# Three alternative matmul orders for the gate and up projections of the second feed-forward layer

A Trainium2 kernel in raw Bass, reviewed for correctness before it was run.

## The reference

~~~python
import jax, jax.numpy as jnp
from jax import lax
import numpy as np
D_MODEL = 2048
BATCH = 1
SEQ = 256
DEPTH = 2
HEAD_DIM = 128
N_MIX_HEADS = D_MODEL // HEAD_DIM
N_ATTN_HEADS = 3 * N_MIX_HEADS // 4
N_SGU_GROUPS = N_MIX_HEADS - N_ATTN_HEADS
SGU_GROUP = HEAD_DIM
ATTN_WIDTH = N_ATTN_HEADS * HEAD_DIM
SGU_WIDTH = N_SGU_GROUPS * SGU_GROUP
MIX_IN = 3 * ATTN_WIDTH + 2 * SGU_WIDTH
CHUNK = 128
DILATED_BRANCHES = ((128, 1), (512, 4), (2048, 16))
BRANCH_BLOCK = 128
ROPE_THETA = 500000.0
ROPE_DIM = HEAD_DIM // 4
CONV_WIDTH = 3
D_FF = -(-8 * D_MODEL // (3 * 256)) * 256
N_EVEN = (DEPTH + 1) // 2
N_ODD = DEPTH // 2
EPS = 1e-6
kernel_name = "hybrid_dilated_attn_sgu_shortconv_adaln"
def rmsnorm(x, g):
    xf = x.astype(jnp.float32)
    y = xf * lax.rsqrt(jnp.mean(xf * xf, axis=-1, keepdims=True) + EPS)
    return (y * g.astype(jnp.float32)).astype(x.dtype)
def rope_tables(positions):
    inv_freq = ROPE_THETA ** (-jnp.arange(0, ROPE_DIM, 2, dtype=jnp.float32) / ROPE_DIM)
    ang = positions.astype(jnp.float32)[..., None] * inv_freq
    return jnp.cos(ang)[:, :, None, :], jnp.sin(ang)[:, :, None, :]
def apply_partial_rope(t, cos, sin):
    half = ROPE_DIM // 2
    t1 = t[..., :half].astype(jnp.float32)
    t2 = t[..., half:ROPE_DIM].astype(jnp.float32)
    rot = jnp.concatenate([t1 * cos - t2 * sin, t2 * cos + t1 * sin], axis=-1).astype(t.dtype)
    return jnp.concatenate([rot, t[..., ROPE_DIM:]], axis=-1)
def _dilated_branch(q, k, v, span, dilation):
    b, s, h, d = q.shape
    n = s // dilation
    nb = -(-n // BRANCH_BLOCK)
    pad = nb * BRANCH_BLOCK - n
    def to_sub(t):
        t = t.reshape(b, n, dilation, h, d).transpose(0, 2, 1, 3, 4)
        t = jnp.pad(t, ((0, 0), (0, 0), (0, pad), (0, 0), (0, 0)))
        return t.reshape(b, dilation, nb, BRANCH_BLOCK, h, d)
    def with_prev(t):
        prev = jnp.pad(t, ((0, 0), (0, 0), (1, 0), (0, 0), (0, 0), (0, 0)))[:, :, :nb]
        return jnp.concatenate([prev, t], axis=3)
    qs = to_sub(q)
    kb = with_prev(to_sub(k))
    vb = with_prev(to_sub(v))
    scores = jnp.einsum("brnqhd,brnkhd->brnqhk", qs, kb).astype(jnp.float32) * (d ** -0.5)
    qi = jnp.arange(BRANCH_BLOCK)[:, None]
    kj = jnp.arange(2 * BRANCH_BLOCK)[None, :]
    dist = qi + BRANCH_BLOCK - kj
    band = (dist >= 0) & (dist <= span)
    not_first = jnp.arange(nb)[:, None, None] > 0
    valid = band[None] & (not_first | (kj >= BRANCH_BLOCK)[None])
    scores = jnp.where(valid[None, None, :, :, None, :], scores, -jnp.inf)
    m = jnp.max(scores, axis=-1, keepdims=True)
    p = jnp.exp(scores - m)
    l = jnp.sum(p, axis=-1)
    o = jnp.einsum("brnqhk,brnkhd->brnqhd", p, vb.astype(jnp.float32)) / l[..., None]
    lse = m[..., 0] + jnp.log(l)
    def from_sub(t):
        t = t.reshape(b, dilation, nb * BRANCH_BLOCK, *t.shape[4:])[:, :, :n]
        t = jnp.moveaxis(t, 1, 2)
        return t.reshape(b, s, *t.shape[3:])
    return from_sub(o), from_sub(lse)
def dilated_attention(q, k, v):
    outs, lses = zip(*[_dilated_branch(q, k, v, w // dil, dil) for w, dil in DILATED_BRANCHES])
    alpha = jax.nn.softmax(jnp.stack(lses, axis=-1), axis=-1)
    o = sum(alpha[..., i, None] * outs[i] for i in range(len(outs)))
    return o.astype(q.dtype)
def spatial_gating(u, v, w_s, b_s):
    b, s, _ = u.shape
    shp = (b, s // CHUNK, CHUNK, N_SGU_GROUPS, SGU_GROUP)
    u = jax.nn.gelu(u).reshape(shp)
    v = jax.nn.gelu(v).reshape(shp)
    w = w_s * jnp.tril(jnp.ones((CHUNK, CHUNK), w_s.dtype))
    mixed = jnp.einsum("gts,bnsgc->bntgc", w, v) + b_s.T[:, :, None]
    return (u * mixed).reshape(b, s, SGU_WIDTH)
def attn_sgu_mixer(h, w_in, w_s, b_s, w_out, cos, sin):
    b, s, _ = h.shape
    z = h @ w_in
    q, k, v, u, vg = jnp.split(
        z, [ATTN_WIDTH, 2 * ATTN_WIDTH, 3 * ATTN_WIDTH, 3 * ATTN_WIDTH + SGU_WIDTH], axis=-1)
    hs = (b, s, N_ATTN_HEADS, HEAD_DIM)
    q = apply_partial_rope(q.reshape(hs), cos, sin)
    k = apply_partial_rope(k.reshape(hs), cos, sin)
    attn = dilated_attention(q, k, v.reshape(hs)).reshape(b, s, ATTN_WIDTH)
    sgu = spatial_gating(u, vg, w_s, b_s)
    return jnp.concatenate([attn, sgu], axis=-1) @ w_out
def short_conv_mixer(h, w_in, conv_w, w_out):
    gb, gc, hx = jnp.split(h @ w_in, 3, axis=-1)
    y = gc * hx
    s = y.shape[1]
    y_pad = jnp.pad(y, ((0, 0), (CONV_WIDTH - 1, 0), (0, 0)))
    conv = sum(conv_w[j] * y_pad[:, j:j + s] for j in range(CONV_WIDTH))
    return (gb * conv) @ w_out
def swiglu(h, w_gate, w_up, w_down):
    return (jax.nn.silu(h @ w_gate) * (h @ w_up)) @ w_down
def setup_inputs(seed: int = 0) -> dict:
    key = jax.random.key(seed)
    ks = jax.random.split(key, 20)
    nrm = jax.random.normal
    f32 = jnp.float32
    d = D_MODEL
    x = nrm(ks[0], (BATCH, SEQ, d), f32)
    c = nrm(ks[1], (BATCH, d), f32)
    positions = (jnp.arange(SEQ, dtype=jnp.int32)[None, :]
                 + jax.random.randint(ks[2], (BATCH, 1), 0, 4096, dtype=jnp.int32))
    ada_w = nrm(ks[3], (DEPTH, d, 6 * d), f32) * (0.5 * d ** -0.5)
    ada_b = nrm(ks[4], (DEPTH, 6 * d), f32) * 0.02
    norm_mix = 1.0 + 0.02 * nrm(ks[5], (DEPTH, d), f32)
    norm_ffn = 1.0 + 0.02 * nrm(ks[6], (DEPTH, d), f32)
    ab_w_in = nrm(ks[7], (N_EVEN, d, MIX_IN), f32) * d ** -0.5
    sgu_w = nrm(ks[8], (N_EVEN, N_SGU_GROUPS, CHUNK, CHUNK), f32) * CHUNK ** -0.5
    sgu_b = 1.0 + 0.1 * nrm(ks[9], (N_EVEN, N_SGU_GROUPS, CHUNK), f32)
    ab_w_out = nrm(ks[10], (N_EVEN, ATTN_WIDTH + SGU_WIDTH, d), f32) * (ATTN_WIDTH + SGU_WIDTH) ** -0.5
    conv_w_in = nrm(ks[11], (N_ODD, d, 3 * d), f32) * d ** -0.5
    conv_w = nrm(ks[12], (N_ODD, CONV_WIDTH, d), f32) * CONV_WIDTH ** -0.5
    conv_w_out = nrm(ks[13], (N_ODD, d, d), f32) * d ** -0.5
    ffn_w_gate = nrm(ks[14], (DEPTH, d, D_FF), f32) * d ** -0.5
    ffn_w_up = nrm(ks[15], (DEPTH, d, D_FF), f32) * d ** -0.5
    ffn_w_down = nrm(ks[16], (DEPTH, D_FF, d), f32) * D_FF ** -0.5
    final_norm = 1.0 + 0.02 * nrm(ks[17], (d,), f32)
    return {"x": x, "c": c, "positions": positions, "ada_w": ada_w, "ada_b": ada_b,
            "norm_mix": norm_mix, "norm_ffn": norm_ffn, "ab_w_in": ab_w_in,
            "sgu_w": sgu_w, "sgu_b": sgu_b, "ab_w_out": ab_w_out,
            "conv_w_in": conv_w_in, "conv_w": conv_w, "conv_w_out": conv_w_out,
            "ffn_w_gate": ffn_w_gate, "ffn_w_up": ffn_w_up, "ffn_w_down": ffn_w_down,
            "final_norm": final_norm}
def reference(x, c, positions, ada_w, ada_b, norm_mix, norm_ffn, ab_w_in, sgu_w, sgu_b,
              ab_w_out, conv_w_in, conv_w, conv_w_out, ffn_w_gate, ffn_w_up, ffn_w_down,
              final_norm):
    cos, sin = rope_tables(positions)
    c_act = jax.nn.silu(c)
    for layer in range(DEPTH):
        mod = (c_act @ ada_w[layer] + ada_b[layer])[:, None, :]
        sh_m, sc_m, g_m, sh_f, sc_f, g_f = jnp.split(mod, 6, axis=-1)
        h = rmsnorm(x, norm_mix[layer]) * (1 + sc_m) + sh_m
        i = layer // 2
        if layer % 2 == 0:
            mix = attn_sgu_mixer(h, ab_w_in[i], sgu_w[i], sgu_b[i], ab_w_out[i], cos, sin)
        else:
            mix = short_conv_mixer(h, conv_w_in[i], conv_w[i], conv_w_out[i])
        x = x + g_m * mix
        h = rmsnorm(x, norm_ffn[layer]) * (1 + sc_f) + sh_f
        x = x + g_f * swiglu(h, ffn_w_gate[layer], ffn_w_up[layer], ffn_w_down[layer])
    return rmsnorm(x, final_norm)
_drawn_inputs = setup_inputs
def setup_inputs(seed=0):
    import zlib
    import numpy as np
    out = dict(_drawn_inputs(seed))
    spreads = {}
    factors = {'norm_mix': 4.439, 'norm_ffn': 6.395, 'sgu_b': 4.6, 'final_norm': 2.832}
    for name, (base, spread) in spreads.items():
        noise = np.random.default_rng([zlib.crc32(name.encode()), seed]).standard_normal(out[name].shape)
        drawn = base * np.exp(spread * noise) if base else spread * noise
        out[name] = __import__('jax').numpy.asarray(drawn.astype(out[name].dtype))
    for name, factor in factors.items():
        out[name] = (out[name] * factor).astype(out[name].dtype)
    return out
~~~

## The kernel before

This version passed the check below.

Parts that the change does not touch are left out, as marked.

~~~python
from contextlib import ExitStack
import numpy as np
import concourse.bass as bass
from concourse import mybir
F32 = mybir.dt.float32
F32R = mybir.dt.float32r
I32 = mybir.dt.int32
ALU = mybir.AluOpType
ACT = mybir.ActivationFunctionType
AX_X = mybir.AxisListType.X
P = 128
D = 2048
S = 256
KT = D // P
HEADS = 12
GROUPS = 4
D_FF = 5632
COLS = 512
SCALE = float(P) ** -0.5
EPS = 1e-6
ROPE_DIM = 32
HALF = ROPE_DIM // 2
ROPE_THETA = 500000.0
MASKED = -1e30
BRANCHES = ((128, 1), (512, 4), (2048, 16))
HALF_PI = float(np.pi / 2)
SIN_MAX = 3.1415925
TWO_PI_A = 6.28125
TWO_PI_B = round((2 * np.pi - TWO_PI_A) * 2**19) / 2**19
TWO_PI_C = 2 * np.pi - TWO_PI_A - TWO_PI_B
ROUND = 12582912.0
RAW = 8
HIGH = 6
ADA_SLOTS = 6
ADA_COLS = 1024
SH_M, SC_M, G_M, SH_F, SC_F, G_F = range(6)
U_IN, U_OUT, U_F0, U_CI, U_CO, U_F1, U_END = 0, 44, 60, 192, 240, 256, 388
PIECES = 2 * U_END
Q, K, V, SG_U, SG_V = (0, 1, 2), (3, 4, 5), (6, 7, 8), 9, 10
IN_ORDER = (0, 3, 6, 1, 4, 7, 2, 5, 8, 10, 9)
EARLY = 8
VISITS = ([(c, (0,)) for c in IN_ORDER]
          + [(c, (k,)) for k in (1, 2, 3) for c in IN_ORDER[:EARLY]]
          + [(c, (1, 2, 3)) for c in IN_ORDER[EARLY:]])
IN_UNITS = [(v, c, k) for v, (c, ks) in enumerate(VISITS) for k in ks]
LAST = {c: v for v, (c, ks) in enumerate(VISITS)}
UNIT_OF = {v: max(u for u, x in enumerate(IN_UNITS) if x[0] == v) for v in range(len(VISITS))}
VISIT_AT = {u: v for v, u in UNIT_OF.items()}
BEFORE = {v: w for v, (c, ks) in enumerate(VISITS) for w in range(v) if VISITS[w][0] == c}
SEEDED = [v for v in BEFORE if len(VISITS[v][1]) == 1]
KEPT = {c: n for n, c in enumerate((0, 3, 1, 4, 2, 5, 9, 10))}
FIRST_OF = {k: min(u for u, x in enumerate(IN_UNITS) if x[2] == k) for k in range(4)}
G_OUT = len(VISITS)
CHUNKS = 11
HALVES = (range(0, 6), range(6, 11))
FEED_UNITS = 12 * CHUNKS
F_VISITED = 4
F_UNITS = [(k, c, w) for k in range(4) for c in range(F_VISITED) for w in range(2)]
GROUP_UNITS = ([len(ks) for c, ks in VISITS] + 4 * [4] + len(F_UNITS) * [1] + (12 - 2 * F_VISITED) * [4] + 4 * [6]
               + 10 * [4] + 4 * [5] + 16 * [4] + 12 * [4] + 4 * [6] + 10 * [4] + 4 * [5])
G_F0 = G_OUT + 4
SEEDED += [G_F0 + n for n in range(2 * F_VISITED, len(F_UNITS))]
G_CI = G_F0 + 30 + 6 * F_VISITED
G_CO, G_F1 = G_CI + 12, G_CI + 16
GROUP_END = [sum(GROUP_UNITS[:g + 1]) - 1 for g in range(len(GROUP_UNITS))]
OUT_UNITS = ([(n, k) for k in (0, 1, 3, 2) for n in range(2)]
             + [(n, k) for n in range(2, 4) for k in range(4)])
OUT_LAST = {n: u for u, (n, k) in enumerate(OUT_UNITS)}
GROUP_END[G_OUT:G_OUT + 4] = [U_OUT + OUT_LAST[n] for n in range(4)]
GROUP_END[G_CI], GROUP_END[G_F1] = U_CI + 6, U_F1 + 6
CLOSING = {2 * u + 1: g for g, u in enumerate(GROUP_END)}
USED_TO = [0]
for _v in range(PIECES):
    USED_TO.append(USED_TO[-1] + (_v not in CLOSING))
def visited(f, c):
    return f == 0 and c < F_VISITED
def gate_group(f, c):
    if f:
        return G_F1 + 2 * c + (4 if c >= 6 else 0)
    if c < F_VISITED:
        return G_F0 + 6 * F_VISITED + 2 * c
    return G_F0 + 6 * F_VISITED + 2 * c + (4 if c >= 6 else 0)
def chunk_frames(f, half):
    at = [{}, {}, {}]
    for i, c in enumerate(half):
        first = 6 * F_VISITED + 2 * c
        gate = 6 if f and c == 0 else 8 * i + 3
        for d, n in zip(at, (first, first + 1, first + 3) if visited(f, c) else (gate, 8 * i + 7, 8 * i + 9)):
            d[n] = c
    return at
ADA = ([(0, SH_M, q) for q in range(4)] + [(0, G_M, n) for n in range(2)]
       + [(0, SH_F, q) for q in range(4)] + [(0, G_F, n) for n in range(2)]
       + [(1, w, n) for w in (SC_M, SH_M, SC_F, G_M, SH_F, G_F) for n in range(2)])
QUARTERS = 4
QUARTER_OF = {j: (k, q) for k, w in ((0, SH_M), (1, SH_F)) for q in range(4) for j in (ADA.index((0, w, q)),)}
GATES = ((0, G_M), (0, G_F), (1, G_M), (1, G_F))
OPS = [(j, k) for j in range(len(ADA)) for k in range(KT)]
ANGLES_AT, TRIG_AT = 3, 5
REDUCE_AT = {9: 1, 17: 2, 25: 3}
def is_row(j):
    return ADA[j][1] in (G_M, G_F)
def halves(j):
    return 1 if j in QUARTER_OF else 2
def cols_done(layer, which, n):
    j = ADA.index((layer, which, n))
    return COLS_BEFORE[j, halves(j) - 1] + 1
def rows_done(layer, which, n):
    return ROWS_BEFORE[ADA.index((layer, which, n)), 1] + 1
def norm_mod(k, layer, which, q):
    return cols_done(layer, which, q // 2 if k > 1 else q)
def norm_gain(k, q):
    return 8 + 2 * (k - 2) + q // 2 + 1 if k > 1 else 4 * k + q + 1
ADA_PACE = ((-1, KT), (8, 32), (16, 48), (24, 64), (33, 80), (42, 93), (50, 108), (U_F0 - 1, 124), (U_F0 + 19, 160), (U_F0 + 42, 192), (U_F1 + 14, 384), (U_END, 384))
def ada_to(u):
    for (u0, a0), (u1, a1) in zip(ADA_PACE, ADA_PACE[1:]):
        if u <= u1:
            return a0 + (a1 - a0) * (max(u, u0) - u0) // (u1 - u0)
SCORE_UNIT = (32, 33, 34, 35, 36, 37, 39, 40, 41, 42, 43, 44)
U_SG = 45
SCORE_AT = {u: n for n, u in enumerate(SCORE_UNIT)}
QK_TURNS = ((30, 0, 0, 0), (31, 0, 1, 0), (32, 0, 0, 1), (33, 0, 1, 1), (34, 1, 0, 0), (35, 1, 1, 0),
            (36, 1, 0, 1), (37, 1, 1, 1), (38, 2, 0, 0), (39, 2, 1, 0), (40, 2, 0, 1), (41, 2, 1, 1))
QK_TURNS = tuple(sorted(QK_TURNS))
QK_AT = {u: [b for b, q in enumerate(QK_TURNS) if q[0] == u] for u in range(U_SG + 2)}
QK_INDEX = {q[1:]: b for b, q in enumerate(QK_TURNS)}
BOUNDARY = [u + d for u in (U_F0, U_CI, U_F1) for d in (-2, -1, 0, 1)]
ADA_REDUCE = {}
for j in range(QUARTERS, len(ADA)):
    u = next(u for u in range(U_END) if ada_to(u) > OPS.index((j, KT - 1))) + 2
    free = [v for v in range(u, U_END) if v - 4 not in SCORE_UNIT and v not in BOUNDARY and not (is_row(j) and v - 4 in BOUNDARY)]
    ADA_REDUCE[j] = tuple(free[:halves(j)])
F_TURNS = {max(ADA_REDUCE[j][0], U_F0 + q + 1): q for j, (k, q) in QUARTER_OF.items() if k and q}
ADA_AT = {u: [(j, n) for j, at in ADA_REDUCE.items() for n, v in enumerate(at) if v == u] for u in range(U_END)}
REDUCED = [(q, 0) for q in range(QUARTERS)] + [r for u in range(U_END) for r in ADA_AT[u]]
RED_INDEX = {r: n for n, r in enumerate(REDUCED)}
ROWS_BEFORE = {r: sum(is_row(j) for j, n in REDUCED[:i]) for i, r in enumerate(REDUCED)}
COLS_BEFORE = {r: i - ROWS_BEFORE[r] for i, r in enumerate(REDUCED)}
RES = ([(G_OUT + n, n, t, n == 3) for n in range(4) for t in range(2)]
       + [(gate_group(0, 5) + 2 + n, n, t, False) for n in range(4) for t in range(2)]
       + [(gate_group(0, 10) + 2 + n, n, t, n == 3) for n in range(4) for t in range(2)]
       + [(G_CO + n, n, t, n == 3) for n in range(4) for t in range(2)]
       + [(gate_group(1, 5) + 2 + n, n, t, False) for n in range(4) for t in range(2)]
       + [(gate_group(1, 10) + 2 + n, n, t, n == 3) for n in range(4) for t in range(2)])
RES_GATE = ((0, G_M), (0, G_F), (0, G_F), (1, G_M), (1, G_F), (1, G_F))
R_OUT, R_F0, R_CO, R_F1 = 0, 8, 24, 32
BY_VE = [sum(r[3] for r in RES[:i]) for i in range(len(RES) + 1)]
BY_POOL = [i - BY_VE[i] for i in range(len(RES) + 1)]
NORM_RES = (None, R_OUT, R_F0 + 8, R_CO, R_F1 + 8)
NORM_OF = {r: k for k in range(1, 5) for r in range(NORM_RES[k], NORM_RES[k] + 8)}
SCALED_VE = [(k, i) for k in (1, 2, 3) for i in (0, 1)]
SCALED_SA = [(k, i) for k in range(4) for i in range(8) if (k, i) not in SCALED_VE]
TURN_BANKS = ((4, 5, 6), (4, 5, 6), (4, 5, 6), (4, 5, 6))
TURNS = 5 * [[(t, q) for q in range(4) for t in range(2)]]
# ... lines 154 to 156 left out
def heads_by(u):
    return sum(v + 4 <= u for v in SCORE_UNIT)
def acc_bank(g, t):
    return 2 * (g % 2) + t
def mod_column(layer, which, n):
    return 6 * KT * layer + KT * which + n
def decoder_kernel(nc, x_in, c_col, pos, ada_w, ada_b, g_mix, g_ffn, w_in, sgu_w, sgu_b, w_out,
                   conv_in, conv_w, conv_out, ff_gate, ff_up, ff_down, g_fin, freq_in, ident_in,
                   mask_in, out):
    with ExitStack() as ctx:
        def sb(name, shape, dt=F32):
            return ctx.enter_context(nc.sbuf_tensor(name, shape, dt))
        def sems(names):
            return [ctx.enter_context(nc.semaphore(n)) for n in names.split()]
        ARENA = 68
        sb("arena", [P, ARENA * 256])
        base = nc.sbuf_base - ARENA * 1024
        def at(name, kb, shape, dt=F32):
            return nc.alloc_sbuf_tensor_at(name, [P, *shape], dt, offset=base + kb * 1024)
        xns = [at("xn0", 52, [3, COLS])] + 4 * [at("xn", 0, [3, COLS])]
        hfs = [at("hf0", 58, [3, COLS])] + 4 * [at("hf", 6, [3, COLS])]
        kept = at("kept", 0, [len(KEPT), 2, COLS])
        mixed = at("mixed", 0, [KT, 2 * S], F32R)
        vtok = at("vtok", 32, [2, HEADS * P])
        mask = at("mask", 44, [3 * P])
        wst = at("wst", 46, [GROUPS, P])
        qkT = at("qkT", 52, [2, 4, S])
        prob = at("prob", 60, [2, 3 * P])
        probT = at("probT", 63, [2, 3 * P])
        ra = at("ra", 66, [2, 4, ROPE_DIM])
        rb = at("rb", 67, [2, 4, ROPE_DIM])
        gated = at("gated", 52, [2, COLS])
        gc = at("gc", 32, [2, COLS])
        yt = at("yt", 36, [2, COLS])
        gb = at("gb", 40, [2, COLS])
        taps = at("taps", 44, [4, S])
        convd = at("convd", 48, [4, S])
        silu = at("silu", 0, [2, COLS])
        prod = at("prod", 4, [2, COLS])
        fkept = at("fkept", 44, [6, 2, COLS])
        fkept3 = at("fkept3", 12, [2, 2, COLS])
        gfin = at("gfin", 12, [D])
        act = at("act", 20, [24, 2 * S], F32R)
        x = sb("x", [P, 2, D])
        h = sb("h", [P, KT, 2 * S], F32R)
        final = nc.alloc_sbuf_tensor_at("final", [P, 8, COLS], F32, offset=nc.sbuf_base - KT * 2 * S * 4)
        raw = sb("raw", [P, RAW, 2, COLS])
        wlo = nc.alloc_sbuf_tensor_at("wlo", [P, RAW, 2, COLS], F32R, offset=nc.sbuf_base - RAW * 2 * COLS * 4)
        whi = [sb(f"whi{s}", [P, 2, COLS], F32R) for s in range(HIGH)]
        ada = sb("ada", [P, ADA_SLOTS, ADA_COLS])
        acc = sb("acc", [P, 2, ADA_COLS])
# ... lines 208 to 234 left out
        ps = ctx.enter_context(nc.psum_tensor("ps", [P, 8, COLS], F32))
        Q_BANK, S_BANK, P_BANK, O_BANK, ADA_BANK = 4, 5, 6, 7, 7
# ... lines 237 to 261 left out
        N_CONST = 10
        def consumed(engine, v):
            if v in CLOSING:
                engine.wait_ge(acc_done[1], CLOSING[v] + 1)
            else:
                engine.wait_ge(piece_used, USED_TO[v + 1])
        def summed(engine, a):
            j, k = OPS[a]
# ... lines 270 to 292 left out
        def freed(engine, g, t):
            engine.wait_ge(acc_free[acc_bank(g, t)], g // 2 + 1)
        def rows(w):
            return w.rearrange("(t p) n -> p t n", p=P)
# ... lines 297 to 339 left out
        def _(sp):
            where = weight_pieces()
            def load_piece(v):
                if v >= RAW:
                    consumed(sp, v - RAW)
                sp.dma_start(raw[:, v % RAW], next(where)).then_inc(raw_loaded[v % RAW], 16)
            def load_ada(a):
                j, k = OPS[a]
# ... lines 348 to 354 left out
                else:
                    col = D * which + ADA_COLS * n
                    src = w[:, col:col + ADA_COLS]
                sp.dma_start(to, src).then_inc(ada_loaded[a % ADA_SLOTS], 16)
            sp.dma_start(cact[:, :], c_col).then_inc(c_loaded, 16)
            for a in range(ADA_SLOTS):
# ... lines 361 to 383 left out
        def _(pool):
            def rope(i, kind):
# ... lines 386 to 390 left out
                cs, sn = (v[:, :, :].unsqueeze(2).to_broadcast([P, 2, 4, ROPE_DIM]) for v in (cosf, sinf))
                nc.gpsimd.tensor_tensor(ra[:, :, :, :], zz, cs, ALU.mult).then_inc(rope_step, 1)
                nc.gpsimd.tensor_tensor(rb[:, :, :, 0:HALF], z[:, :, :, HALF:ROPE_DIM], sn[:, :, :, 0:HALF], ALU.mult)\
                    .then_inc(rope_step, 1)
# ... lines 395 to 422 left out
        def _(sa):
            def hi_piece(v):
                if v >= HIGH:
                    consumed(sa, v - HIGH)
                sa.wait_ge(raw_loaded[v % RAW], 16 * (v // RAW + 1))
                nc.scalar.activation(whi[v % HIGH][:, :, :], raw[:, v % RAW], ACT.Copy).then_inc(hi_ready, 1)
            def hi_next(u, half):
                if half:
# ... lines 431 to 448 left out
            def evict(dst, g, t, func=ACT.Copy):
                sa.wait_ge(acc_done[t], g + 1)
                nc.scalar.activation(dst, ps[:, acc_bank(g, t), :], func).then_inc(acc_free[acc_bank(g, t)], 1)
            def seed(src, g, t, before):
                freed(sa, before, t)
                freed(sa, g - 2, t)
                nc.scalar.activation(ps[:, acc_bank(g, t), :], src, ACT.Copy).then_inc(seeded, 1)
            def square_of(s, n, t):
                if s:
# ... lines 458 to 733 left out
        def _(ve):
            def lo_piece(v):
                ve.wait_ge(hi_ready, v + 1)
                nc.vector.tensor_tensor(wlo[:, v % RAW], raw[:, v % RAW], whi[v % HIGH][:, :, :].bitcast(F32),
                                        ALU.subtract).then_inc(lo_ready, 1)
            def lo_next(u, half):
                if half:
# ... lines 741 to 743 left out
            def ada_op(a):
# ... lines 745 to 747 left out
                if k == 0 and j >= 2:
                    ve.wait_ge(red_done, RED_INDEX[j - 2, halves(j - 2) - 1] + 1)
                if k == 0 and is_row(j):
                    col = mod_column(layer, which, 8 * n)
# ... lines 752 to 757 left out
                if k == 0 and not is_row(j):
                    nc.vector.tensor_scalar(to, src, c, None, ALU.mult).then_inc(ada_step, 1)
                else:
                    if k:
# ... lines 762 to 774 left out
            def keep_cols(j):
                ve.wait_ge(red_done, RED_INDEX[j, 0] + 1)
                of = ps[:, ADA_BANK, COLS - 8:COLS].rearrange("p (w f) -> p w f", w=2)
                nc.vector.tensor_tensor(columns_of(mod, j), of, columns_of(adab, j), ALU.add).then_inc(mod_done, 1)
            def keep_turned(j, n):
                ve.wait_ge(red_done, RED_INDEX[j, n] + 1)
# ... lines 781 to 793 left out
            def quarter_gain(j):
# ... lines 795 to 797 left out
                nc.vector.scalar_tensor_tensor(out=gsc[:, 4 * q:4 * q + 4], in0=mod[:, col:col + 4], scalar=1.0,
                                               in1=gain[:, 2 * k, 4 * q:4 * q + 4], op0=ALU.add, op1=ALU.mult)\
                    .then_inc(gsc_ready, 1)
            def scale_gain(layer, sc, n, of):
                ve.wait_ge(mod_done, cols_done(layer, sc, n))
                col = mod_column(layer, sc, 8 * n)
# ... lines 804 to 812 left out
            def norm_lo(k, i):
# ... lines 814 to 816 left out
                if k:
                    scaled(ve, k, i)
                    nc.vector.tensor_copy(hi, src).then_inc(h_hi, 1)
                ve.wait_ge(h_hi, 8 * k + i + 1)
                nc.vector.tensor_tensor(h[:, 4 * q:4 * q + 4, S + P * t:S + P * t + P], src, hi.bitcast(F32),
                                        ALU.subtract).then_inc(h_ready, 1)
            def norm_scaled(k, i, layer, sh):
# ... lines 824 to 827 left out
                for m in range(4):
                    f = 4 * q + m
                    col = mod_column(layer, sh, f)
                    nc.vector.tensor_scalar(hfs[k][:, i % 3, P * m:P * m + P],
                                            ps[:, TURN_BANKS[k][i % len(TURN_BANKS[k])], P * m:P * m + P],
                                            gsc[:, f:f + 1], mod[:, col:col + 1], ALU.mult, ALU.add).then_inc(hf_ve, 1)
            def norm(k, layer, sh, of, u):
                scale_gain(layer, sh + 1, 0, of)
                scale_gain(layer, sh + 1, 1, of)
# ... lines 837 to 862 left out
            def residual(r):
                g, n, t, on_ve = RES[r]
                layer, which = RES_GATE[r // 8]
                ve.wait_ge(acc_done[t], g + 1)
                ve.wait_ge(row_done, rows_done(layer, which, n // 2))
                if r >= 2 and RES[r - 2][3]:
# ... lines 869 to 871 left out
                nc.vector.tensor_tensor(tmp[:, r % 2, :], ps[:, acc_bank(g, t), :], grow[:, COLS * n:COLS * n + COLS],
                                        ALU.mult).then_inc(acc_free[acc_bank(g, t)], 1)
                if on_ve:
                    freed(ve, g, t)
# ... lines 876 to 895 left out
            def feed(f, u0):
                u = u0
                for half in HALVES:
                    nd, nu = len(half), 8 * len(half)
                    silu_at, prod_at, turn_at = chunk_frames(f, half)
                    for n in range(nu + 4 * nd):
                        if u0 + (2 if f else 0) <= u + n < u0 + FEED_UNITS - 2:
                            lo_next(u + n, 0)
                            if n in prod_at:
                                c = prod_at[n]
                                g = gate_group(f, c) + 1
                                for t in range(2):
                                    e = 2 * (CHUNKS * f + c) + t
                                    freed(ve, g - 1, t)
                                    if e >= 2:
                                        ve.wait_ge(act_turned, e - 1)
                                    ve.wait_ge(acc_done[t], g + 1)
                                    nc.vector.tensor_tensor(prod[:, t, :], ps[:, acc_bank(g, t), :], silu[:, t, :],
                                                            ALU.mult).then_inc(acc_free[acc_bank(g, t)], 1)
                            if n >= nu and (n - nu) % nd == nd - 1:
                                r = (R_F0, R_F1)[f] + (8 if half[0] else 0) + 2 * ((n - nu) // nd)
# ... lines 917 to 942 left out
            def add_visit(v):
                for t in range(2):
                    of = kept_of(VISITS[v][0], t)
                    ve.wait_ge(acc_done[t], v + 1)
                    freed(ve, BEFORE[v], t)
                    nc.vector.tensor_tensor(of, ps[:, acc_bank(v, t), :], of, ALU.add).then_inc(acc_free[acc_bank(v, t)], 1)
            def angle(n, ins):
                ins.then_inc(ang_step, 1)
                ve.wait_ge(ang_step, n)
            def angles():
# ... lines 953 to 982 left out
            for n in range(U_SG + 2):
                m = SCORE_AT.get(n - 1)
                if m is not None:
                    ve.wait_ge(e_done, 2 * m + 2)
                    nc.vector.reciprocal(rden[:, m, :], den[:, m, :]).then_inc(rden_done, 1)
                m = SCORE_AT.get(n)
                if m is not None:
                    ve.wait_ge(sc_done, m + 1)
                    if m >= 2:
# ... lines 992 to 999 left out
                lo_next(n, 0)
                if VISIT_AT.get(n) in BEFORE and VISIT_AT[n] not in SEEDED:
                    add_visit(VISIT_AT[n])
                lo_next(n, 1)
# ... lines 1004 to 1009 left out
                if n == U_SG:
                    ve.wait_ge(gelu_ready, 2)
                    for t in range(2):
                        ve.wait_ge(mix_done, t + 1)
                        for g in range(GROUPS):
                            cols = slice(P * g, P * g + P)
                            nc.vector.scalar_tensor_tensor(out=gated[:, t, cols], in0=ps[:, S_BANK - t, cols],
                                                           scalar=sgub[:, g:g + 1], in1=kept[:, KEPT[SG_U], t, cols],
# ... lines 1018 to 1043 left out
            for n in range(2, 51):
# ... lines 1045 to 1047 left out
                if i < 4 and step == 7:
                    for t in range(2):
                        ve.wait_ge(acc_done[t], g + 1)
                        freed(ve, g - 1, t)
                        if i:
                            ve.wait_ge(y_turned, 2 * i)
                        nc.vector.tensor_tensor(yt[:, t, :], ps[:, acc_bank(g, t), :], gc[:, t, :], ALU.mult)\
                            .then_inc(acc_free[acc_bank(g, t)], 1)
                lo_next(u, 1)
                if n in (2, 4):
# ... lines 1058 to 1086 left out
                ada_ops(u)
            for n in range(3, 14):
                lo_next(U_CO + n, 0)
                if n % 4 == 3:
                    residual(R_CO + 2 * (n // 4))
                    residual(R_CO + 2 * (n // 4) + 1)
                lo_next(U_CO + n, 1)
                keep_mod(U_CO + n)
                ada_ops(U_CO + n)
            norm(3, 1, SH_F, 3, U_F1)
            feed(1, U_F1)
            ve.wait_ge(gfin_loaded, 16)
            ve.wait_ge(x_pool, BY_POOL[NORM_RES[4] + 6])
            ve.wait_ge(act_ready, 4 * CHUNKS)
            for i in range(6):
                t, n = i // 3, i % 3
                nc.vector.tensor_tensor(final[:, 4 * t + n, :], x[:, t, COLS * n:COLS * n + COLS],
                                        gfin[:, COLS * n:COLS * n + COLS], ALU.mult).then_inc(gained, 1)
            def store(t, n):
                to, r = final[:, 4 * t + n, :], rstd[:, t:t + 1]
                if n < 3:
                    ve.wait_ge(gained, 3 * t + n + 1)
                    nc.vector.tensor_scalar(to, to, r, None, ALU.mult).then_inc(out_ready, 1)
                else:
                    nc.vector.scalar_tensor_tensor(out=to, in0=x[:, t, COLS * n:COLS * n + COLS], scalar=r,
                                                   in1=gfin[:, COLS * n:COLS * n + COLS], op0=ALU.mult, op1=ALU.mult)\
                        .then_inc(out_ready, 1)
            residual(NORM_RES[4] + 6)
            mean(4, 0)
            inverse(4, 0)
            ve.wait_ge(rstd_ready, 9)
            for n in (3, 0, 1, 2):
                store(0, n)
            residual(NORM_RES[4] + 7)
            mean(4, 1)
            inverse(4, 1)
            ve.wait_ge(rstd_ready, 10)
            store(1, 2)
            store(1, 3)
        @block.tensor
        def _(pe):
            def half_unit(u, g, t, first, last, of, k0, half):
                v = 2 * u + half
                on = g in SEEDED
                to = ps[:, acc_bank(g, t), :]
                if t == 0:
                    pe.wait_ge(lo_ready, v + 1)
                for k in range(2):
                    high = of[:, k0 + 2 * half + k, P * t:P * t + P]
                    low = of[:, k0 + 2 * half + k, S + P * t:S + P * t + P]
                    begin = first and half == 0 and k == 0
                    end = last and half == 1 and k == 1
                    nc.tensor.matmul(to, high, whi[v % HIGH][:, k, :], start=begin, stop=False, skip_group_check=on)
                    nc.tensor.matmul(to, high, wlo[:, v % RAW, k, :], start=False, stop=False, skip_group_check=on)
                    ins = nc.tensor.matmul(to, low, whi[v % HIGH][:, k, :], start=False, stop=end, skip_group_check=on)
                if last and half == 1:
                    ins.then_inc(acc_done[t], 1)
                elif t == 1:
                    ins.then_inc(piece_used, 1)
            def begin(g, t):
                if g in SEEDED:
                    pe.wait_ge(seeded, 2 * SEEDED.index(g) + t + 1)
                elif g >= 2:
                    freed(pe, g - 2, t)
            def unit(u, g, n, nu, of, ready=None, value=None, k0=None):
                by_tokens = ((0, 0), (1, 0), (0, 1), (1, 1))
                by_pieces = ((0, 0), (0, 1), (1, 0), (1, 1))
                for half, t in by_tokens if n == nu - 1 else by_pieces:
                        if n == 0 and half == 0:
                            begin(g, t)
                        if ready is not None and half == 0:
                            pe.wait_ge(ready, value(t))
                        half_unit(u, g, t, n == 0 and g not in SEEDED, n == nu - 1, of, 4 * n if k0 is None else k0, half)
            def tokens_unit(u, g, t, n, nu, of, k0=None, between=None):
                if n == 0:
                    begin(g, t)
                for half in range(2):
                    half_unit(u, g, t, n == 0, n == nu - 1, of, 4 * n if k0 is None else k0, half)
                    if half == 0 and between is not None:
                        norm_turn(*between)
            def last_units(u, g, nu, of, k=None):
                for t in range(2):
                    for d in range(2):
                        tokens_unit(u + d, g, t, nu - 2 + d, nu, of, None, (k, 0) if k and t and d else None)
            def ready_sums(j, n):
                summed(pe, OPS.index((j, KT - 1)))
                if COLS_BEFORE[j, n]:
                    pe.wait_ge(mod_done, COLS_BEFORE[j, n])
                if ROWS_BEFORE[j, n]:
                    pe.wait_ge(row_done, ROWS_BEFORE[j, n])
                return acc[:, j % 2, :]
            def reduce_cols(j):
                pe.wait_ge(ones_ready, 1)
                sums = ready_sums(j, 0)
                for n in range(8):
                    ins = nc.tensor.matmul(ps[:, ADA_BANK, COLS - 8 + n:COLS - 7 + n], sums[:, P * n:P * n + P],
                                           ones_r[:, 0:1].bitcast(F32), start=True, stop=True)
                ins.then_inc(red_done, 1)
            def turn_cols(j, n):
                sums = ready_sums(j, n)
                for m in range(4):
                    col = COLS * n + P * m
                    ins = turn(ps[:, ADA_BANK, P * m:P * m + P], sums[:, col:col + P])
                ins.then_inc(red_done, 1)
            def reduce_row(j, n):
                ready_sums(j, n)
                pe.wait_ge(ones_ready, 1)
                pe.wait_ge(row_lo, ROWS_BEFORE[j, n] + 1)
                nc.tensor.matmul(ps[:, ADA_BANK, :], ones_r[:, :], grow_high[:, row_columns(j, n)], start=True, stop=False)
                nc.tensor.matmul(ps[:, ADA_BANK, :], ones_r[:, :], acc_low[:, j % 2, COLS * n:COLS * n + COLS],
                                 start=False, stop=True).then_inc(red_done, 1)
            def reduce_ada(u):
                for j, n in ADA_AT[u]:
                    if heads_by(u):
                        pe.wait_ge(o_ready, min(HEADS, heads_by(u)))
                    if is_row(j):
                        reduce_row(j, n)
                    elif j in QUARTER_OF:
                        reduce_cols(j)
                    else:
                        turn_cols(j, n)
            def turn(to, src):
                return nc.tensor.transpose(to, src, ident[:, :])
            def norm_turn(k, i):
                pe.wait_ge(xn_ready, 8 * k + i + 1)
                banks = TURN_BANKS[k]
                if i >= len(banks):
                    scaled(pe, k, i - len(banks))
                for m in range(4):
                    ins = turn(ps[:, banks[i % len(banks)], P * m:P * m + P], xns[k][:, i % 3, P * m:P * m + P])
                ins.then_inc(turned, 1)
            def norm_units(k, u, g):
                pe.wait_ge(h_ready, 8 * k + 1)
# ... lines 1220 to 1231 left out
            def feed(f, u0):
                u = u0
                for half in HALVES:
                    nd, nu = len(half), 8 * len(half)
                    silu_at, prod_at, turn_at = chunk_frames(f, half)
                    for n in range(nu + 4 * nd):
                        if f == 0 and u == u0 and n < 8 * F_VISITED:
                            k, c, w = F_UNITS[n]
                            if n == 0:
# ... lines 1241 to 1245 left out
                                tokens_unit(u0 + 1, G_F0 + 1, 1, 0, 1, h)
                            elif n > 1:
                                unit(u0 + n, G_F0 + n, 0, 1, h, h_ready, lambda t: 8 + 2 * k + t + 1, 4 * k)
                        elif u + n >= u0 + 8:
                            if n < nu:
                                unit(u + n, gate_group(f, half[n // 8]) + n % 8 // 4, n % 4, 4, h)
                            else:
                                m = n - nu
                                g = gate_group(f, half[-1]) + 2 + m // nd
                                if half[0] and n >= nu + 4 * nd - 2:
                                    if n == nu + 4 * nd - 2:
                                        last_units(u + n, g, nd, act, None if f else 2)
                                elif m < nd:
                                    unit(u + n, g, m, nd, act, act_ready,
                                         lambda t: 2 * (CHUNKS * f + half[m]) + t + 1)
                                else:
                                    unit(u + n, g, m % nd, nd, act)
                        if f == 0 or u + n >= u0 + 8:
# ... lines 1264 to 1266 left out
                            if n in turn_at:
                                c = turn_at[n]
                                for t in range(2):
                                    e = 2 * (CHUNKS * f + c) + t
                                    freed(pe, gate_group(f, c) + 1, t)
                                    if e >= 2:
                                        pe.wait_ge(act_ready, e - 1)
                                    for m in range(4):
                                        ins = turn(ps[:, 4 + t, P * m:P * m + P], prod[:, t, P * m:P * m + P])
                                    ins.then_inc(act_turned, 1)
                            reduce_ada(u + n)
                    u += nu + 4 * nd
            def out_unit(n):
                m, k = OUT_UNITS[n]
# ... lines 1281 to 1286 left out
            def heads_out(n):
                m = SCORE_AT.get(n - 4)
                if m is not None:
                    pe.wait_ge(pt_copied, m + 1)
                    if m:
# ... lines 1292 to 1296 left out
                    whole(pe, V[m // 4])
                    nc.tensor.matmul(ps[:, O_BANK, 0:S], vtok[:, 0, P * m:P * m + P], probT[:, m % 2, 0:S],
                                     start=True, stop=False)
                    nc.tensor.matmul(ps[:, O_BANK, P:S], vtok[:, 1, P * m:P * m + P], probT[:, m % 2, S:3 * P],
                                     start=False, stop=True).then_inc(o_done, 1)
            pe.wait_ge(pool_const, 2)
            pe.wait_ge(const_loaded, 16 * N_CONST)
# ... lines 1304 to 1306 left out
            for n in range(U_SG + 2):
# ... lines 1308 to 1318 left out
                for b in QK_AT[n]:
# ... lines 1320 to 1325 left out
                    for m in range(2):
                        for t in range(2):
                            col = P * (2 * p + m)
                            ins = turn(ps[:, Q_BANK, S * m + P * t:S * m + P * t + P], kept[:, KEPT[(Q, K)[kind][i]], t, col:col + P])
                    ins.then_inc(qk_turned, 1)
                m = SCORE_AT.get(n)
                if m is not None:
# ... lines 1333 to 1340 left out
                if m is not None:
# ... lines 1342 to 1344 left out
                    for q in range(3):
                        ins = turn(ps[:, P_BANK, P * q:P * q + P], prob[:, m % 2, P * q:P * q + P])
                    ins.then_inc(pt_done, 1)
                heads_out(n)
                if n == U_SG:
# ... lines 1350 to 1353 left out
                    for t in range(2):
                        for g in range(GROUPS):
                            cols = slice(P * g, P * g + P)
                            ins = nc.tensor.matmul(ps[:, S_BANK - t, cols], wst[:, g, :], kept[:, KEPT[SG_V], t, cols],
                                                   start=True, stop=True)
                        ins.then_inc(mix_done, 1)
                if n == U_SG + 1:
                    pe.wait_ge(gated_ready, 2 * GROUPS)
                    for p in range(2):
                        for m in range(2):
                            for t in range(2):
                                col = P * (2 * p + m)
                                ins = turn(ps[:, S_BANK - p, S * m + P * t:S * m + P * t + P], gated[:, t, col:col + P])
                        ins.then_inc(sg_turned, 1)
                reduce_ada(n)
            for n in range(U_SG + 2 - U_OUT, 14):
# ... lines 1370 to 1375 left out
            for n in range(8, 50):
# ... lines 1377 to 1382 left out
                if i < 4 and step in (9, 10):
# ... lines 1384 to 1390 left out
                    for m in range(2):
                        for t in range(2):
                            col = P * (2 * p + m)
                            ins = turn(ps[:, 4 + p, S * m + P * t:S * m + P * t + P], yt[:, t, col:col + P])
                    ins.then_inc(y_turned, 1)
                if i and step == 1:
                    freed(pe, G_CI + 3 * i - 1, 0)
                    freed(pe, G_CI + 3 * i - 1, 1)
                    for p in range(2):
# ... lines 1400 to 1404 left out
                        for m in range(2):
                            for t in range(2):
                                col = P * (2 * p + m)
                                ins = turn(ps[:, 6 - 2 * p, S * m + P * t:S * m + P * t + P], gb[:, t, col:col + P])
                        ins.then_inc(gb_turned, 1)
                reduce_ada(u)
            for n in range(2, 14):
# ... lines 1412 to 1427 left out
def kernel(**inputs):
# ... lines 1429 to 1458 left out
    aps = {k: nc.dram_tensor(k, v.shape, mybir.dt.from_np(v.dtype), kind="ExternalInput").ap()
           for k, v in arrays.items()}
    out = nc.dram_tensor("out", (S, D), F32, kind="ExternalOutput").ap()
# ... lines 1462 to 1465 left out
~~~

## The change

Six of the second layer's eleven feed-forward chunks issue their three split-precision products (high by high, high by low, low by high) in a different form, chosen per accumulation group by `FORM_OF`. Chunks 2 and 3 split each product into two 256-column halves. Chunks 4 and 5 keep the same moving weights for two matmuls in a row. Chunks 7 and 8 alternate between the two token tiles' PSUM banks through a new `both_unit`. Sums, semaphores and piece accounting are meant to stay as they were, so the forms can run side by side in one kernel.

~~~diff
--- before.py
+++ after.py
@@ -79,8 +79,10 @@
         return G_F1 + 2 * c + (4 if c >= 6 else 0)
     if c < F_VISITED:
         return G_F0 + 6 * F_VISITED + 2 * c
     return G_F0 + 6 * F_VISITED + 2 * c + (4 if c >= 6 else 0)
+FORM_OF = {gate_group(1, c) + w: form for form, cs in (("halves", (2, 3)), ("moving", (4, 5)), ("banks", (7, 8)))
+           for c in cs for w in range(2)}
 def chunk_frames(f, half):
     at = [{}, {}, {}]
     for i, c in enumerate(half):
         first = 6 * F_VISITED + 2 * c
@@ -1128,28 +1130,67 @@
             def half_unit(u, g, t, first, last, of, k0, half):
                 v = 2 * u + half
                 on = g in SEEDED
                 to = ps[:, acc_bank(g, t), :]
+                form = FORM_OF.get(g)
                 if t == 0:
                     pe.wait_ge(lo_ready, v + 1)
                 for k in range(2):
                     high = of[:, k0 + 2 * half + k, P * t:P * t + P]
                     low = of[:, k0 + 2 * half + k, S + P * t:S + P * t + P]
                     begin = first and half == 0 and k == 0
                     end = last and half == 1 and k == 1
-                    nc.tensor.matmul(to, high, whi[v % HIGH][:, k, :], start=begin, stop=False, skip_group_check=on)
-                    nc.tensor.matmul(to, high, wlo[:, v % RAW, k, :], start=False, stop=False, skip_group_check=on)
-                    ins = nc.tensor.matmul(to, low, whi[v % HIGH][:, k, :], start=False, stop=end, skip_group_check=on)
+                    hi, lo = whi[v % HIGH][:, k, :], wlo[:, v % RAW, k, :]
+                    if form == "halves":
+                        a, b = slice(0, S), slice(S, COLS)
+                        nc.tensor.matmul(to[:, a], high, hi[:, a], start=begin, stop=False, skip_group_check=True)
+                        nc.tensor.matmul(to[:, b], high, hi[:, b], start=False, stop=False, skip_group_check=True)
+                        nc.tensor.matmul(to[:, a], high, lo[:, a], start=False, stop=False, skip_group_check=True)
+                        nc.tensor.matmul(to[:, b], high, lo[:, b], start=False, stop=False, skip_group_check=True)
+                        nc.tensor.matmul(to[:, a], low, hi[:, a], start=False, stop=end, skip_group_check=True)
+                        ins = nc.tensor.matmul(to[:, b], low, hi[:, b], start=False, stop=end, skip_group_check=True)
+                    elif form == "moving":
+                        nc.tensor.matmul(to, high, hi, start=begin, stop=False, skip_group_check=on)
+                        nc.tensor.matmul(to, low, hi, start=False, stop=False, skip_group_check=on)
+                        ins = nc.tensor.matmul(to, high, lo, start=False, stop=end, skip_group_check=on)
+                    else:
+                        nc.tensor.matmul(to, high, hi, start=begin, stop=False, skip_group_check=on)
+                        nc.tensor.matmul(to, high, lo, start=False, stop=False, skip_group_check=on)
+                        ins = nc.tensor.matmul(to, low, hi, start=False, stop=end, skip_group_check=on)
                 if last and half == 1:
                     ins.then_inc(acc_done[t], 1)
                 elif t == 1:
                     ins.then_inc(piece_used, 1)
+            def both_unit(u, g, n, nu, of):
+                if n == 0:
+                    begin(g, 0)
+                    begin(g, 1)
+                for half in range(2):
+                    v = 2 * u + half
+                    pe.wait_ge(lo_ready, v + 1)
+                    for k in range(2):
+                        first = n == 0 and half == 0 and k == 0
+                        last = n == nu - 1 and half == 1 and k == 1
+                        q = 4 * n + 2 * half + k
+                        for part in range(3):
+                            w = wlo[:, v % RAW, k, :] if part == 1 else whi[v % HIGH][:, k, :]
+                            for t in range(2):
+                                at = (S if part == 2 else 0) + P * t
+                                ins = nc.tensor.matmul(ps[:, acc_bank(g, t), :], of[:, q, at:at + P], w,
+                                                       start=first and part == 0, stop=last and part == 2)
+                                if last and part == 2:
+                                    ins.then_inc(acc_done[t], 1)
+                    if not (n == nu - 1 and half == 1):
+                        ins.then_inc(piece_used, 1)
             def begin(g, t):
                 if g in SEEDED:
                     pe.wait_ge(seeded, 2 * SEEDED.index(g) + t + 1)
                 elif g >= 2:
                     freed(pe, g - 2, t)
             def unit(u, g, n, nu, of, ready=None, value=None, k0=None):
+                if FORM_OF.get(g) == "banks":
+                    both_unit(u, g, n, nu, of)
+                    return
                 by_tokens = ((0, 0), (1, 0), (0, 1), (1, 1))
                 by_pieces = ((0, 0), (0, 1), (1, 0), (1, 1))
                 for half, t in by_tokens if n == nu - 1 else by_pieces:
                         if n == 0 and half == 0:
~~~

## The check

The check is the build for the chip, then a run in the instruction-level simulator with its race detector on. The run must end, and the outputs must be finite and agree with the reference within bounds. The ways it can end:

A. it passes
B. a data race: two accesses to the same memory (SBUF, PSUM or DRAM) that nothing orders, a PSUM bank conflict among them
C. a semaphore race: a wait that different increments can meet, or an increment or clear that is not ordered with a wait and can change what the wait sees
D. deadlock or hang: instructions wait on each other for ever, whether the build finds the cycle, the simulator stops, or the run times out
E. NaN or inf turns up in an output or on the way
F. wrong values: finite, but they differ from the reference by more than the check allows
G. a read of memory that was never written or still holds another tile's data, or an access out of bounds
H. the build refuses the kernel: no space, an operand or instruction that the hardware rules do not allow, or a check of the builder such as low-precision accumulation
I. the chip stops the program with an error

## The review, before the run

**Which groups are affected.** In layer 1 the groups run as 12 gate/up groups, 4 down groups, 10 gate/up groups and 4 down groups. `gate_group(1, c)` therefore gives offsets 4–7 from `G_F1` for chunks 2 and 3, 8–11 for chunks 4 and 5, and 18–21 for chunks 7 and 8. The down groups at offsets 12–15 and 26–29 are not hit. No key is in `SEEDED`, whose largest entries lie in the layer-0 range from `G_F0`. All affected groups reach PE through `unit(u + n, gate_group(f, half[n // 8]) + n % 8 // 4, n % 4, 4, h)`. They carry neither `ready` nor `k0`, so the early return in `unit` drops nothing.

**"halves": written bits, the riskiest place.** Only `to[:, a]` carries `start=begin`; the first write to `to[:, b]` has `start=False`. The bank still holds group g-2, with its bits set in all 512 columns. The result is right only if the start on columns 0–255 also clears the bits of columns 256–511. The Trainium skill's "PSUM — Partial Sum Buffer" says a starting matmul clears the bits of the whole 2 KiB bank on the quadrants it writes. `to` is one such bank (512 fp32), and M = 128 covers all four quadrants. The first write to `b` therefore overwrites and later ones add. A second start on `b` would have been the mistake, because it would clear the bits of `a`. Each half gets all three products, both halves end with `stop=end`, and `skip_group_check=True` covers the unusual grouping. The two token tiles use different banks.

**"moving".** The products are high·hi, low·hi and high·lo. `start` is on the first and `stop` on the last. Only the rounding order changes.

**"banks": operands.** Part 0 is high·hi, part 1 is high·lo, and part 2 is low·hi with `at = S + P * t`. The index `q = 4 * n + 2 * half + k` equals the old `k0 + 2 * half + k`. `start` occurs once per bank, at the first k with part 0. `stop` occurs once per bank, at the last k with part 2.

**"banks": counts.** Four units of two pieces give eight pieces. `piece_used` is raised seven times, and the closing piece is covered by `acc_done[1]`. That matches `USED_TO` and `CLOSING`. `acc_done[0]` and `acc_done[1]` each rise once per group, and no instruction carries two increments.

**Weight slots.** `hi_piece` overwrites `whi` only after `consumed(sa, v - HIGH)`. The increment sits on the last t = 1 matmul of the piece. PE completes matmuls in order, so every earlier read of that slot is finished, in all three forms. `wlo` slot reuse at distance 8 follows from the same chain through `hi_ready`.

**PSUM reuse.** `begin(g, 0)` and `begin(g, 1)` both precede the first write in `both_unit`. They wait for the evictions of g-2 from both banks. The readers still wait for `acc_done[t]` at g + 1.

**Deadlock.** Waiting for t = 1 before writing t = 0 is a little stricter than before. Group g-2 ended five units before g begins, and its eviction needs no piece of g. With only six `whi` slots, ScalarE and VectorE cannot have been blocked on pieces that far ahead. In the last unit, `acc_done[0]` still needs only the low parts of that unit's two pieces, as in the old `by_tokens` order. The first piece is now released earlier.

**Names and shapes.** `begin` is a local boolean in `half_unit`, as before, and the closure function in `both_unit`. The local `at` there harmlessly hides the allocator helper. Slicing an access pattern again, as `hi[:, a]` does, has precedent in `sums[:, P * n:P * n + P]`. Operand dtypes are unchanged, and 256 columns fit one bank.

**Least trust:** the `start=False` first write to `to[:, b]`, which is right only with whole-bank clearing.

A 88%, B 1%, C 1%, D 2%, E 0.5%, F 5%, G 0.5%, H 1.5%, I 0.5%

Forecast: A

## The result

The version passed the check. It also gave the right result on a Trainium2 chip.

## Which parts matter

Each of these was run through the same check:

- the change without its part at lines 1139 to 1141 (from `nc.tensor.matmul(to, high, whi[v % HIGH][:, k, :], start=begin, stop=F`) of the kernel before: passed the check

## Why

The new orders hold because each keeps the same three products, the same first-write rule per bank, and the release of each piece no earlier than its last read.

**Written bits in "halves".** Only `nc.tensor.matmul(to[:, a], high, hi[:, a], start=begin, stop=False, skip_group_check=True)` carries the start. The first write to `to[:, b]` has `start=False`, and the bank still holds group g-2. The Trainium skill's page "PSUM — Partial Sum Buffer" says a starting matmul clears the written bits of its whole 2 KiB bank on every quadrant it writes. `to` is 512 fp32 columns, one bank, and the output spans all 128 partitions. The first write to columns 256–511 therefore overwrites, and later ones add.

The small slip here would be `start=begin` on the `b` line as well. It would clear the bits of columns 0–255 just after they were written. The next write there, high by `lo[:, a]`, would then overwrite the high by `hi` product of the first of sixteen contraction tiles. The result would be finite wrong values (not run).

**"moving".** The products are only reordered. The start is on the first and `stop=end` on the last. The last matmul reads `wlo`, while the last read of `whi` comes one matmul earlier. PE completes matmuls in order, so the increment on `ins` still follows every read of both slots.

**Piece counts in "banks".** `both_unit` runs four units of two pieces and raises `piece_used` under `if not (n == nu - 1 and half == 1):`, which gives seven. The eighth piece closes the group, and `consumed` waits on `acc_done[1]` for it. This is what `USED_TO` counts. Without that condition the group's last matmul would carry two increments, `acc_done[1]` and `piece_used` (not run).

**Start and stop in "banks".** `start=first and part == 0` is true once for each t, and the two t have different banks. `stop=last and part == 2` is true once for each, and there `acc_done[t]` rises once. The index `q = 4 * n + 2 * half + k` equals the old `k0 + 2 * half + k` for these calls, which pass no `k0`.

**Waiting order in "banks".** In PE's program group g-2 comes first, then g-1, then `begin(g, 0)` and `begin(g, 1)`. Each waits for the eviction of g-2 from its bank. The old first unit made the same two waits, with six matmuls for t = 0 between them. Those six raised nothing, since `piece_used` rises only at t = 1 and `acc_done` only at the group's end. Moving the second wait up therefore withholds no signal from another engine. In the last unit the first piece is released earlier than before.

**What the runs decide.** The whole change passed and gave the right result on the chip. The change without the part at lines 1139 to 1141 also passed. That run leaves chunks 2 to 5 in the old order, so "banks" stands without the other two forms. "halves" and "moving" were run only together. Whether "halves" would pass the check without `skip_group_check=True` was not run, and no timing is shown.

## On a chip

A simulator pass alone would leave open whether the silicon clears the bits of the columns that the starting matmul in "halves" does not write. The skill's PSUM page reports that clearing as measured on trn2, and the right result on a Trainium2 chip agrees with it. How fast each form runs is not settled by anything shown.

## The review in hindsight

The forecast was right. The deciding step was the "halves" paragraph: it asked what the bank holds before the first write to `to[:, b]`, closed that with whole-bank clearing, and saw that a second start would have been the mistake. The count of seven `piece_used` increments plus one closing piece closed the other real risk.

The deadlock step was looser than it needed to be. It argued from distance, "ScalarE and VectorE cannot have been blocked on pieces that far ahead", although ScalarE's loop is among the lines left out. The printed code gives a tighter argument: between the old `begin(g, 0)` and `begin(g, 1)` PE raised no semaphore, so making both waits first cannot starve any engine.

## What to carry to other kernels

When an unseeded matmul output is split into column ranges of one PSUM bank that accumulate at the same time, look for exactly one start per accumulation in that bank and quadrant, on the first matmul issued there, with every other range beginning without one. When matmuls are reordered, check that each increment still sits on an instruction that completes no earlier than the last read of every slot it releases, and recount increments per group, the closing piece included. When a wait moves earlier, list the signals that engine used to raise, and the DMAs it used to start, between the old and the new place; check each of them for a new cycle.
